# A change to a kernel

A Trainium2 kernel in Tile. Each change is traced through the code before it is run; then its result is given, and at the end why.

## The reference

~~~python
import math
import jax, jax.numpy as jnp
from jax import lax
import numpy as np
D_MODEL = 1024
BATCH = 1
SEQ = 2048
DEPTH = 1
N_META = 16
N_HEADS = 16
HEAD_DIM = 64
D_ATTN = N_HEADS * HEAD_DIM
D_CONV = D_MODEL
CONV_K = 31
Q_BLOCK = 128
LN_EPS = 1e-5
DEEPNORM_ALPHA = (2.0 * DEPTH) ** 0.25
DEEPNORM_BETA = (8.0 * DEPTH) ** -0.25
SPLITS = (D_ATTN, D_ATTN, D_ATTN,
          D_ATTN,
          D_CONV, D_CONV,
          D_CONV,
          D_MODEL, D_MODEL)
D_IN = sum(SPLITS)
kernel_name = "stickbreak_conformer_gated_hybrid"
def layer_norm(x, g, b):
    xf = x.astype(jnp.float32)
    mu = jnp.mean(xf, axis=-1, keepdims=True)
    var = jnp.mean(jnp.square(xf - mu), axis=-1, keepdims=True)
    return ((xf - mu) * lax.rsqrt(var + LN_EPS) * g.astype(jnp.float32)
            + b.astype(jnp.float32)).astype(x.dtype)
def stick_breaking_block(q_blk, k_pre, v_pre, q_start):
    nq, nk = q_blk.shape[2], k_pre.shape[2]
    z = jnp.einsum('bhqd,bhkd->bhqk', q_blk, k_pre).astype(jnp.float32) * (HEAD_DIM ** -0.5)
    q_pos = q_start + jnp.arange(nq)
    k_pos = jnp.arange(nk)
    mask = k_pos[None, :] < q_pos[:, None]
    log_beta = jax.nn.log_sigmoid(z)
    log_1m_beta = jnp.where(mask, log_beta - z, 0.0)
    csum = jnp.cumsum(log_1m_beta, axis=-1)
    suffix = csum[..., -1:] - csum
    attn = jnp.where(mask, jnp.exp(log_beta + suffix), 0.0)
    out = jnp.einsum('bhqk,bhkd->bhqd', attn, v_pre.astype(jnp.float32))
    return out.astype(q_blk.dtype)
def stick_breaking_attention(q, k, v):
    length = q.shape[2]
    bounds = [0, *range(N_META, length, Q_BLOCK), length]
    outs = []
    for lo, hi in zip(bounds[:-1], bounds[1:]):
        outs.append(stick_breaking_block(q[:, :, lo:hi], k[:, :, :hi], v[:, :, :hi], lo))
    return jnp.concatenate(outs, axis=2)
def causal_depthwise_conv(u, w, b):
    y = lax.conv_general_dilated(
        u, w[:, None, :].astype(u.dtype), window_strides=(1,), padding=[(CONV_K - 1, 0)],
        dimension_numbers=('NWC', 'WIO', 'NWC'), feature_group_count=u.shape[-1])
    return y + b
def hybrid_layer(x, w_in, dw_w, dw_b, conv_ln_g, conv_ln_b, w_attn_out, w_conv_out,
                 w_out, post_ln_g, post_ln_b):
    bsz, length, _ = x.shape
    proj = x @ w_in
    idx = np.cumsum(SPLITS)[:-1].tolist()
    q, k, v, z_a, u_c, g_c, z_c, gate_a, gate_c = jnp.split(proj, idx, axis=-1)
    def heads(t):
        return t.reshape(bsz, length, N_HEADS, HEAD_DIM).transpose(0, 2, 1, 3)
    o = stick_breaking_attention(heads(q), heads(k), heads(v))
    o = o.transpose(0, 2, 1, 3).reshape(bsz, length, D_ATTN)
    y_a = (o * jax.nn.silu(z_a)) @ w_attn_out
    u = u_c * jax.nn.sigmoid(g_c)
    c = causal_depthwise_conv(u, dw_w, dw_b)
    c = jax.nn.silu(layer_norm(c, conv_ln_g, conv_ln_b))
    y_c = (c * jax.nn.silu(z_c)) @ w_conv_out
    h = jax.nn.sigmoid(gate_a) * y_a + jax.nn.sigmoid(gate_c) * y_c
    out = h @ w_out
    return layer_norm(DEEPNORM_ALPHA * x + out, post_ln_g, post_ln_b)
def setup_inputs(seed: int = 0) -> dict:
    key = jax.random.key(seed)
    ks = jax.random.split(key, 16)
    f32 = jnp.float32
    x = jax.random.normal(ks[0], (BATCH, SEQ, D_MODEL), f32)
    meta_tokens = jax.random.normal(ks[1], (N_META, D_MODEL), f32)
    emb_ln_g = 1.0 + 0.02 * jax.random.normal(ks[2], (D_MODEL,), f32)
    emb_ln_b = 0.02 * jax.random.normal(ks[3], (D_MODEL,), f32)
    w_in = jax.random.normal(ks[4], (DEPTH, D_MODEL, D_IN), f32) * D_MODEL ** -0.5
    v_lo = 2 * D_ATTN
    col_scale = jnp.ones((D_IN,), f32).at[v_lo:v_lo + D_ATTN].set(DEEPNORM_BETA)
    w_in = w_in * col_scale
    dw_w = jax.random.normal(ks[5], (DEPTH, CONV_K, D_CONV), f32) * CONV_K ** -0.5
    dw_b = 0.02 * jax.random.normal(ks[6], (DEPTH, D_CONV), f32)
    conv_ln_g = 1.0 + 0.02 * jax.random.normal(ks[7], (DEPTH, D_CONV), f32)
    conv_ln_b = 0.02 * jax.random.normal(ks[8], (DEPTH, D_CONV), f32)
    w_attn_out = jax.random.normal(ks[9], (DEPTH, D_ATTN, D_MODEL), f32) * (D_ATTN ** -0.5 * DEEPNORM_BETA)
    w_conv_out = jax.random.normal(ks[10], (DEPTH, D_CONV, D_MODEL), f32) * (D_CONV ** -0.5 * DEEPNORM_BETA)
    w_out = jax.random.normal(ks[11], (DEPTH, D_MODEL, D_MODEL), f32) * (D_MODEL ** -0.5 * DEEPNORM_BETA)
    post_ln_g = 1.0 + 0.02 * jax.random.normal(ks[12], (DEPTH, D_MODEL), f32)
    post_ln_b = 0.02 * jax.random.normal(ks[13], (DEPTH, D_MODEL), f32)
    return {"x": x, "meta_tokens": meta_tokens, "emb_ln_g": emb_ln_g, "emb_ln_b": emb_ln_b,
            "w_in": w_in, "dw_w": dw_w, "dw_b": dw_b, "conv_ln_g": conv_ln_g,
            "conv_ln_b": conv_ln_b, "w_attn_out": w_attn_out, "w_conv_out": w_conv_out,
            "w_out": w_out, "post_ln_g": post_ln_g, "post_ln_b": post_ln_b}
def reference(x, meta_tokens, emb_ln_g, emb_ln_b, w_in, dw_w, dw_b, conv_ln_g, conv_ln_b,
              w_attn_out, w_conv_out, w_out, post_ln_g, post_ln_b):
    bsz = x.shape[0]
    meta = jnp.broadcast_to(meta_tokens.astype(x.dtype)[None], (bsz, N_META, x.shape[-1]))
    h = jnp.concatenate([meta, x], axis=1)
    h = layer_norm(h, emb_ln_g, emb_ln_b)
    for layer in range(DEPTH):
        h = hybrid_layer(h, w_in[layer], dw_w[layer], dw_b[layer], conv_ln_g[layer],
                         conv_ln_b[layer], w_attn_out[layer], w_conv_out[layer],
                         w_out[layer], post_ln_g[layer], post_ln_b[layer])
    return h[:, N_META:]
_first_inputs = setup_inputs
def setup_inputs(seed=0):
    import zlib
    import numpy as np
    out = dict(_first_inputs(seed))
    spreads = {}
    factors = {'meta_tokens': 8.0,
     'emb_ln_g': 2.777,
     'emb_ln_b': 2.991,
     'dw_b': 8.0,
     'conv_ln_g': 8.0,
     'conv_ln_b': 8.0,
     'post_ln_g': 2.891,
     'post_ln_b': 2.747}
    for name, (base, spread) in spreads.items():
        noise = np.random.default_rng([zlib.crc32(name.encode()), seed]).standard_normal(out[name].shape)
        drawn = base * np.exp(spread * noise) if base else spread * noise
        out[name] = __import__('jax').numpy.asarray(drawn.astype(out[name].dtype))
    for name, factor in factors.items():
        out[name] = (out[name] * factor).astype(out[name].dtype)
    return out
_narrow_inputs = setup_inputs
def setup_inputs(seed=0):
    out = dict(_narrow_inputs(seed))
    wider = {'conv_ln_g': 5.7, 'conv_ln_b': 5.87, 'post_ln_g': 3.25, 'post_ln_b': 3.25}
    for name, times in wider.items():
        mean = out[name].mean()
        out[name] = (mean + times * (out[name] - mean)).astype(out[name].dtype)
    return out
_drawn_inputs = setup_inputs
def setup_inputs(seed=0):
    import zlib
    import numpy as np
    out = dict(_drawn_inputs(seed))
    spreads = {}
    factors = {}
    for name, (base, spread) in spreads.items():
        noise = np.random.default_rng([zlib.crc32(name.encode()), seed]).standard_normal(out[name].shape)
        drawn = base * np.exp(spread * noise) if base else spread * noise
        out[name] = __import__('jax').numpy.asarray(drawn.astype(out[name].dtype))
    for name, factor in factors.items():
        out[name] = (out[name] * factor).astype(out[name].dtype)
    return out
~~~

## The kernel

This version passes the check below.

~~~python
from contextlib import ExitStack, contextmanager
import numpy as np
import concourse.bacc as bacc
import concourse.bass as bass
import concourse.tile as tile
from concourse import mybir
from concourse._compat import with_exitstack
from concourse.bass_utils import run_bass_kernel_spmd
from concourse.masks import make_identity
F32 = mybir.dt.float32
F32R = mybir.dt.float32r
AF = mybir.ActivationFunctionType
ALU = mybir.AluOpType
PSUM = bass.MemoryType.PSUM
DRAM = bass.MemoryType.DRAM
P = 128
D = 1024
KC = D // P
SEQ = 2048
META = 16
HALF = 1024
HD = 64
NPAIR = 8
TAPS = 31
EPS = 1e-5
ALPHA = 2.0 ** 0.25
HIGH = 4000
LOW = 4000
SCALE = HD ** -0.5
@with_exitstack
def tile_stickbreak_hybrid(ctx: ExitStack, tc: tile.TileContext, t, out: bass.AP):
    nc = tc.nc
    const = ctx.enter_context(tc.tile_pool(name="const", bufs=1))
    dram = ctx.enter_context(tc.tile_pool(name="dram", bufs=1, space=DRAM))
    wp = ctx.enter_context(tc.tile_pool(name="wp", bufs=2))
    xp = ctx.enter_context(tc.tile_pool(name="xp", bufs=1))
    sgp = ctx.enter_context(tc.tile_pool(name="sgp", bufs=2))
    psp = ctx.enter_context(tc.tile_pool(name="psp", bufs=2, space=PSUM))
    def bank(tag, bufs):
        return psp.tile([P, 512], F32, tag=tag, bufs=bufs, name="ps_" + tag)
    xn_d = dram.tile([SEQ, D], F32, name="xn_d")
    k_d = dram.tile([NPAIR, 2, P, META + HALF], F32R, name="k_d")
    v_d = dram.tile([META + SEQ, D], F32, name="v_d")
    og_d = dram.tile([D, SEQ], F32, name="og_d")
    c_d = dram.tile([D, SEQ], F32, name="c_d")
    zc_d = dram.tile([D, SEQ], F32, name="zc_d")
    ga_d = dram.tile([D, SEQ], F32, name="ga_d")
    gc_d = dram.tile([D, SEQ], F32, name="gc_d")
    h_d = dram.tile([D, SEQ], F32, name="h_d")
    ident = const.tile([P, P], F32, name="ident")
    make_identity(nc, ident)
    ones = const.tile([P, P], F32, name="ones")
    nc.vector.memset(ones, 1.0 / D)
    eps = const.tile([P, 1], F32, name="eps")
    nc.vector.memset(eps, EPS)
    dww = const.tile([P, KC, TAPS], F32, name="dww")
    vec = const.tile([P, 3, KC], F32, name="vec")
    tail = const.tile([P, KC, TAPS - 1], F32, name="tail")
    with tc.tile_pool(name="setup", bufs=1) as sp:
        rows = sp.tile([TAPS, D], F32, name="rows")
        nc.sync.dma_start(out=rows, in_=t["dw_w"][0])
        vrow = sp.tile([3 * KC, P], F32, name="vrow")
        for i, n in enumerate(("dw_b", "conv_ln_g", "conv_ln_b")):
            nc.sync.dma_start(out=vrow[i * KC:(i + 1) * KC, :],
                              in_=t[n].rearrange("o (k p) -> (o k) p", p=P))
        tp = bank("aT", 2)
        for k in range(KC):
            nc.tensor.transpose(tp[:, k * 32:k * 32 + TAPS], rows[:, k * P:(k + 1) * P], ident[0:TAPS, 0:TAPS])
        nc.vector.tensor_copy(dww, tp[:, 0:KC * 32].rearrange("p (k c) -> p k c", c=32)[:, :, 0:TAPS])
        tp = bank("aT", 2)
        nc.tensor.transpose(tp[:, 0:3 * KC], vrow, ident[0:3 * KC, 0:3 * KC])
        nc.vector.tensor_copy(vec, tp[:, 0:3 * KC].rearrange("p (a k) -> p a k", k=KC))
    @contextmanager
    def background():
        tc.cur_priority += LOW
        yield
        tc.cur_priority -= LOW
    def newton_rstd(pool, n, var, shape, eng=None):
        eng = eng or nc.vector
        ve = pool.tile(shape, F32, tag=n + "_v", name=n + "_v", bufs=1)
        nc.vector.tensor_scalar(ve, var, EPS, None, ALU.add)
        r = pool.tile(shape, F32, tag=n + "_r", name=n + "_r", bufs=1)
        nc.scalar.activation(r, ve, AF.Sqrt)
        nc.vector.reciprocal(r, r)
        q = pool.tile(shape, F32, tag=n + "_q", name=n + "_q", bufs=1)
        eng.tensor_tensor(q, r, r, ALU.mult)
        eng.tensor_tensor(q, q, ve, ALU.mult)
        nc.vector.tensor_scalar(q, q, -0.5, 1.5, ALU.mult, ALU.add)
        eng.tensor_tensor(r, r, q, ALU.mult)
        return r
    def row_stats(pool, xt, n):
        st = pool.tile([P, 2, 6], F32, tag="st", name="st", bufs=2)
        for g in range(2):
            nc.vector.bn_stats(st[0:n, g, :], xt[0:n, g * 512:(g + 1) * 512])
        mv = pool.tile([P, 2], F32, tag="mv", name="mv", bufs=2)
        nc.vector.bn_aggr(mv[0:n], st[0:n])
        ve = pool.tile([P, 1], F32, tag="rs_v", name="rs_v", bufs=2)
        nc.vector.tensor_scalar(ve[0:n], mv[0:n, 1:2], EPS, None, ALU.add)
        r = pool.tile([P, 1], F32, tag="rs_r", name="rs_r", bufs=2)
        nc.scalar.activation(r[0:n], ve[0:n], AF.Sqrt)
        nc.vector.reciprocal(r[0:n], r[0:n])
        q = pool.tile([P, 1], F32, tag="rs_q", name="rs_q", bufs=2)
        nc.vector.scalar_tensor_tensor(q[0:n], r[0:n], r[0:n], ve[0:n], ALU.mult, ALU.mult)
        nc.vector.tensor_scalar(q[0:n], q[0:n], -0.5, 1.5, ALU.mult, ALU.add)
        nc.vector.tensor_tensor(r[0:n], r[0:n], q[0:n], ALU.mult)
        return mv, r
    def bcast(pool, src, name):
        b = pool.tile([P, D], F32, tag=name, name=name, bufs=1)
        nc.sync.dma_start(out=b, in_=src.rearrange("(o d) -> o d", o=1).broadcast_to([P, D]))
        return b
    def split_w(src, shape=(KC, P)):
        raw = wp.tile([P, *shape], F32, tag="raw", name="raw")
        nc.sync.dma_start(out=raw, in_=src)
        wh = wp.tile([P, *shape], F32R, tag="wh", name="wh")
        nc.scalar.copy(wh, raw)
        wl = wp.tile([P, *shape], F32R, tag="wl", name="wl")
        nc.gpsimd.tensor_tensor(wl, raw, wh.bitcast(F32), ALU.subtract)
        return wh, wl
    w_in = t["w_in"][0].rearrange("(k p) c -> p k c", p=P)
    def w_chunk(seg, i):
        c = seg * D + i * P
        return split_w(w_in[:, :, c:c + P])
    def mm3(ps, w, xh, xl, c0, n, wk=lambda a, k: a[:, k, :]):
        wh, wl = w
        for k in range(KC):
            xhk, xlk = xh[:, k, c0:c0 + n], xl[:, k, c0:c0 + n]
            nc.tensor.matmul(ps, wk(wh, k), xhk, start=(k == 0), stop=False)
            nc.tensor.matmul(ps, wk(wh, k), xlk, start=False, stop=False)
            nc.tensor.matmul(ps, wk(wl, k), xhk, start=False, stop=(k == KC - 1))
    def alloc_x():
        xh = xp.tile([P, KC, META + HALF], F32R, tag="xh", name="xh")
        xl = xp.tile([P, KC, META + HALF], F32R, tag="xl", name="xl")
        return xh, xl
    def build_tile(pool, g, b, xh, xl, src, n, col, dst):
        xt = pool.tile([P, D], F32, tag="bx", name="bx", bufs=2)
        nc.sync.dma_start(out=xt[0:n], in_=src)
        mv, r = row_stats(pool, xt, n)
        xn = pool.tile([P, D], F32, tag="bn", name="bn", bufs=1)
        nc.vector.tensor_scalar(xn[0:n], xt[0:n], mv[0:n, 0:1], r[0:n], ALU.subtract, ALU.mult)
        nc.gpsimd.tensor_tensor(xn[0:n], xn[0:n], g[0:n], ALU.mult)
        nc.vector.tensor_tensor(xn[0:n], xn[0:n], b[0:n], ALU.add)
        if dst is not None:
            nc.sync.dma_start(out=dst, in_=xn[0:n])
        for q in range(2):
            tp = bank("aT", 2)
            for k in range(4):
                nc.tensor.transpose(tp[:, k * n:(k + 1) * n],
                                    xn[0:n, (4 * q + k) * P:(4 * q + k + 1) * P], ident[0:n, 0:n])
            tv = tp[:, 0:4 * n].rearrange("p (k c) -> p k c", c=n)
            hi = xh[:, 4 * q:4 * q + 4, col:col + n]
            nc.scalar.copy(hi, tv)
            nc.vector.tensor_tensor(xl[:, 4 * q:4 * q + 4, col:col + n], tv, hi.bitcast(F32), ALU.subtract)
    def build(pool, hf, xh, xl):
        g = bcast(pool, t["emb_ln_g"], "eg")
        b = bcast(pool, t["emb_ln_b"], "eb")
        off = META if hf == 0 else 0
        if hf == 0:
            build_tile(pool, g, b, xh, xl, t["meta_tokens"], META, 0, None)
        for i in range(HALF // P):
            r0 = hf * HALF + i * P
            build_tile(pool, g, b, xh, xl, t["x"][0, r0:r0 + P, :], P, off + i * P, xn_d[r0:r0 + P, :])
    def gate_evac(ps, i, c0, n, kind):
        sg = sgp.tile([P, 512], F32, tag="sg", name="sg")
        nc.scalar.activation(sg[:, 0:n], ps, AF.Sigmoid)
        if kind == "zc":
            nc.vector.tensor_tensor(sg[:, 0:n], ps, sg[:, 0:n], ALU.mult)
        dst = {"zc": zc_d, "ga": ga_d, "gc": gc_d}[kind]
        nc.sync.dma_start(out=dst[i * P:(i + 1) * P, c0:c0 + n], in_=sg[:, 0:n])
    SEG = {"zc": 6, "ga": 7, "gc": 8}
    def gates(hf, xh, xl, items, n=512):
        off = META if hf == 0 else 0
        for (kind, i) in items:
            w = w_chunk(SEG[kind], i)
            for c in range(0, HALF, n):
                ps = bank("mm", 2)[:, 0:n]
                mm3(ps, w, xh, xl, off + c, n)
                gate_evac(ps, i, hf * HALF + c, n, kind)
    def phase_a(hf, xh, xl, fillers):
        off = META if hf == 0 else 0
        ntok = HALF + off
        kchunks = [(0, 348), (348, 346), (694, 346)] if hf == 0 else [(0, 512), (512, 512)]
        kbase = 0 if hf == 0 else META + HALF
        nblk = 8 * (hf + 1)
        with tc.tile_pool(name=f"pa{hf}", bufs=1) as pa:
            d1 = pa.tile([P, 4 * 273], F32, name="d1")
            nc.gpsimd.memset(d1, 0.0)
            def proj_v(g):
                wv = w_in[:, :, 2 * D + g * 256:2 * D + (g + 1) * 256]
                w0 = split_w(wv[:, 0:4, :], (4, 256))
                w1 = split_w(wv[:, 4:8, :], (4, 256))
                tiles = ([(0, META, 0)] if hf == 0 else []) + [
                    (off + i * P, P, META + hf * HALF + i * P) for i in range(8)]
                for (c0, rows_, pos) in tiles:
                    ps = bank("mm", 2)[:, 0:256]
                    for k in range(KC):
                        wh, wl = (w0, w1)[k // 4]
                        a, b = xh[:, k, c0:c0 + P], xl[:, k, c0:c0 + P]
                        nc.tensor.matmul(ps, a, wh[:, k % 4, :], start=(k == 0), stop=False)
                        nc.tensor.matmul(ps, b, wh[:, k % 4, :], start=False, stop=False)
                        nc.tensor.matmul(ps, a, wl[:, k % 4, :], start=False, stop=(k == KC - 1))
                    vs = pa.tile([P, 256], F32, tag="vs", name="vs", bufs=3 - 2 * hf)
                    nc.scalar.copy(vs[0:rows_], ps[0:rows_])
                    nc.sync.dma_start(out=v_d[pos:pos + rows_, g * 256:(g + 1) * 256], in_=vs[0:rows_])
            def proj_k(p):
                w = w_chunk(1, p)
                ks = [pa.tile([P, META + HALF * (hf + 1)], F32R, tag=f"k{h}", name=f"k{h}", bufs=2) for h in range(2)]
                if hf == 1:
                    for h in range(2):
                        nc.gpsimd.dma_start(out=ks[h][:, 0:META + HALF], in_=k_d[p, h])
                for (c, n) in kchunks:
                    ps = bank("mm", 2)[:, 0:n]
                    mm3(ps, w, xh, xl, c, n)
                    for h in range(2):
                        a = slice(h * HD, (h + 1) * HD)
                        o = slice((1 - h) * HD, (2 - h) * HD)
                        dst = ks[h][:, kbase + c:kbase + c + n]
                        nc.scalar.copy(dst[a], ps[a])
                        nc.vector.tensor_tensor(dst[o], ps[a], dst[a].bitcast(F32), ALU.subtract)
                if hf == 0:
                    for h in range(2):
                        nc.sync.dma_start(out=k_d[p, h].bitcast(F32), in_=ks[h][:, 0:META + HALF].bitcast(F32))
                return ks
            def proj_q(p, ci):
                w = w_chunk(0, p)
                qs = [[pa.tile([P, 512], F32R, tag=f"q{h}{s}{ci}", name=f"q{h}{s}{ci}") for s in range(2)]
                      for h in range(2)]
                ps = bank("mm", 2)
                mm3(ps, w, xh, xl, off + ci * 512, 512)
                for h in range(2):
                    a = slice(h * HD, (h + 1) * HD)
                    o = slice((1 - h) * HD, (2 - h) * HD)
                    hi, lo = qs[h]
                    nc.scalar.copy(hi[a], ps[a])
                    nc.vector.tensor_tensor(lo[a], ps[a], hi[a].bitcast(F32), ALU.subtract)
                    nc.scalar.copy(hi[o], ps[a])
                    nc.vector.tensor_tensor(lo[o], ps[a], hi[a].bitcast(F32), ALU.subtract)
                return qs
            def proj_z(p):
                w = w_chunk(3, p)
                za = []
                for c in (0, 512):
                    ps = bank("mm", 2)
                    mm3(ps, w, xh, xl, off + c, 512)
                    sg = sgp.tile([P, 512], F32, tag="sg", name="sg")
                    nc.scalar.activation(sg, ps, AF.Sigmoid)
                    z = pa.tile([P, 512], F32, tag="za", name="za", bufs=3)
                    nc.vector.tensor_tensor(z, ps, sg, ALU.mult)
                    za.append(z)
                return za
            def load_v(p):
                vt = pa.tile([P, nblk, P], F32, tag="vt", name="vt", bufs=2)
                nc.sync.dma_start(
                    out=vt[:, 0:nblk, :],
                    in_=v_d[META:META + nblk * P, p * P:(p + 1) * P].rearrange("(b r) c -> r b c", r=P))
                vm = pa.tile([32, P], F32, tag="vm", name="vm", bufs=2)
                nc.gpsimd.memset(vm, 0.0)
                for h in range(2):
                    nc.sync.dma_start(out=vm[h * META:(h + 1) * META, h * HD:(h + 1) * HD],
                                      in_=v_d[0:META, p * P + h * HD:p * P + (h + 1) * HD])
                return vt, vm
            def attention(p, ci, ks, qs, vt, vm, za):
                for m in range(4 * hf + 2 * ci, 4 * hf + 2 * ci + 2):
                    o_ps = bank("o", 1)[:, 0:256]
                    prev = None
                    for j in range(m, -1, -1):
                        diag, low = j == m, j == 0
                        m0 = META if low else 0
                        nk = 256 + m0
                        ks0 = META + 256 * j - m0
                        f = pa.tile([P, 4 * 273], F32, tag="f", name="f", bufs=2)
                        b = pa.tile([P, 4 * 273], F32, tag="b", name="b", bufs=2)
                        f = f[:, 0:4 * (nk + 1)].rearrange("p (s c) -> p s c", s=4)
                        b = b[:, 0:4 * (nk + 1)].rearrange("p (s c) -> p s c", s=4)
                        for h in range(2):
                            z = None
                            for q in range(2):
                                if low or q == 0:
                                    z = bank("z", 3)
                                z0 = 0 if low else q * 256
                                tq = 2 * m + q - 8 * hf - 4 * ci
                                tk = slice(tq * P, (tq + 1) * P)
                                for s in range(2):
                                    nc.tensor.matmul(z[:, z0:z0 + nk], qs[h][s][:, tk], ks[h][:, ks0:ks0 + nk],
                                                     start=(s == 0), stop=(s == 1))
                                if low:
                                    nc.scalar.activation(f[:, 2 * h + q, 0:nk], z[:, 0:nk], AF.Sigmoid, scale=-SCALE)
                                    nc.scalar.activation(b[:, 2 * h + q, 0:nk], z[:, 0:nk], AF.Sigmoid, scale=SCALE)
                            if not low:
                                zv = z.rearrange("p (q c) -> p q c", q=2)
                                nc.scalar.activation(f[:, 2 * h:2 * h + 2, 0:nk], zv, AF.Sigmoid, scale=-SCALE)
                                nc.scalar.activation(b[:, 2 * h:2 * h + 2, 0:nk], zv, AF.Sigmoid, scale=SCALE)
                        nc.gpsimd.memset(f[:, :, nk:nk + 1], 0.0)
                        if diag:
                            for x, fill in ((f, 1.0), (b, 0.0)):
                                xv = x[:, :, m0:m0 + 256].rearrange("p (h q) c -> p h q c", h=2)
                                nc.gpsimd.affine_select(out=xv, in_=xv, pattern=[[0, 2], [P, 2], [-1, 256]],
                                                        compare_op=ALU.is_gt, fill=fill, base=0,
                                                        channel_multiplier=1)
                        dv = d1[:, 0:4 * (nk + 1)].rearrange("p (s c) -> p s c", s=4)
                        if diag:
                            nc.vector.memset(dv[:, :, nk:nk + 1], 1.0)
                        else:
                            if low:
                                nc.vector.memset(d1[:, 0:4 * 257].rearrange("p (s c) -> p s c", s=4)[:, :, 256:257], 0.0)
                            nc.vector.tensor_copy(dv[:, :, nk:nk + 1], prev[:, :, 0:1])
                        ff = f.rearrange("p s c -> p (s c)")[:, ::-1]
                        dd = d1[:, 0:4 * (nk + 1)][:, ::-1]
                        nc.vector.tensor_tensor_scan(ff, ff, dd, 0.0, ALU.mult, ALU.add)
                        if low:
                            nc.vector.memset(dv[:, :, nk:nk + 1], 0.0)
                        nc.vector.tensor_tensor(b[:, :, m0:nk], b[:, :, m0:nk], f[:, :, m0 + 1:nk + 1], ALU.mult)
                        if low:
                            am = pa.tile([P, 2, 32], F32, tag="am", name="am", bufs=2)
                            nc.vector.tensor_tensor(
                                am.rearrange("p q (h c) -> p h q c", h=2),
                                b[:, :, 0:META].rearrange("p (h q) c -> p h q c", h=2),
                                f[:, :, 1:META + 1].rearrange("p (h q) c -> p h q c", h=2), ALU.mult)
                        prev = f
                        aT = []
                        for h in range(2):
                            tp = bank("aT", 2)
                            for blk in range(2):
                                for q in range(2):
                                    if diag and blk > q:
                                        continue
                                    c = m0 + blk * P
                                    nc.tensor.transpose(tp[:, (2 * blk + q) * P:(2 * blk + q + 1) * P],
                                                        b[:, 2 * h + q, c:c + P], ident)
                            a = pa.tile([P, 512], F32, tag="at", name="at", bufs=4 - hf)
                            if diag:
                                nc.scalar.copy(a[:, 0:256], tp[:, 0:256])
                                nc.scalar.copy(a[:, 384:512], tp[:, 384:512])
                            else:
                                nc.scalar.copy(a, tp)
                            aT.append(a)
                        for blk in range(2):
                            q0 = P if diag and blk else 0
                            for h in range(2):
                                hs = slice(h * HD, (h + 1) * HD)
                                nc.tensor.matmul(o_ps[hs, q0:256], vt[:, 2 * j + blk, hs],
                                                 aT[h][:, blk * 256 + q0:(blk + 1) * 256],
                                                 start=(diag and blk == 0), stop=False)
                        if low:
                            tp = bank("aT", 2)
                            for q in range(2):
                                nc.tensor.transpose(tp[0:32, q * P:(q + 1) * P], am[:, q, :], ident)
                            a = pa.tile([32, 256], F32, tag="atm", name="atm", bufs=1)
                            nc.scalar.copy(a, tp[0:32, 0:256])
                            nc.tensor.matmul(o_ps, vm, a, start=False, stop=True)
                    g0 = (m % 2) * 256
                    og = pa.tile([P, 256], F32, tag="og", name="og", bufs=2)
                    nc.vector.tensor_tensor(og, o_ps, za[ci][:, g0:g0 + 256], ALU.mult)
                    nc.sync.dma_start(out=og_d[p * P:(p + 1) * P, m * 256:(m + 1) * 256], in_=og)
            def conv(i):
                wg = w_chunk(5, i)
                wu = w_chunk(4, i)
                u = pa.tile([P, TAPS - 1 + HALF], F32, tag="u", name="u", bufs=2 - hf)
                pad = TAPS - 1 - off
                if hf == 0:
                    nc.gpsimd.memset(u[:, 0:pad], 0.0)
                else:
                    nc.gpsimd.tensor_copy(u[:, 0:pad], tail[:, i, :])
                for (c, n) in kchunks:
                    ps = bank("mm", 2)[:, 0:n]
                    mm3(ps, wg, xh, xl, c, n)
                    sg = sgp.tile([P, 512], F32, tag="sg", name="sg")
                    nc.scalar.activation(sg[:, 0:n], ps, AF.Sigmoid)
                    ps = bank("mm", 2)[:, 0:n]
                    mm3(ps, wu, xh, xl, c, n)
                    nc.vector.tensor_tensor(u[:, pad + c:pad + c + n], ps, sg[:, 0:n], ALU.mult)
                if hf == 0:
                    nc.gpsimd.tensor_copy(tail[:, i, :], u[:, HALF:HALF + TAPS - 1])
                acc = pa.tile([P, HALF], F32, tag="acc", name="acc", bufs=2 - hf)
                with background():
                    nc.vector.tensor_scalar(acc, u[:, 0:HALF], dww[:, i, 0:1], vec[:, 0, i:i + 1],
                                            ALU.mult, ALU.add)
                    for k in range(1, TAPS):
                        nc.vector.scalar_tensor_tensor(acc, u[:, k:k + HALF], dww[:, i, k:k + 1], acc,
                                                       ALU.mult, ALU.add)
                    nc.sync.dma_start(out=c_d[i * P:(i + 1) * P, hf * HALF:(hf + 1) * HALF], in_=acc)
            print("free A", tc_free(tc))
            def prep(p):
                if p % 2 == 0:
                    proj_v(p // 2)
                ks = proj_k(p)
                vt, vm = load_v(p)
                za = proj_z(p)
                return ks, vt, vm, za
            cur = prep(0)
            qs = [proj_q(0, 0), proj_q(0, 1)]
            for p in range(NPAIR):
                more = p + 1 < NPAIR
                ks, vt, vm, za = cur
                with tc.high_priority(HIGH):
                    attention(p, 0, ks, qs[0], vt, vm, za)
                    attention(p, 1, ks, qs[1], vt, vm, za)
                if more:
                    cur = prep(p + 1)
                    q0 = proj_q(p + 1, 0)
                conv(p)
                gates(hf, xh, xl, fillers.get(p, []))
                if more:
                    qs = [q0, proj_q(p + 1, 1)]
    def phase_b(hf, nxt, between):
        with tc.tile_pool(name=f"pb{hf}", bufs=1) as pb:
            def small(tag, bufs=2):
                return pb.tile([P, 512], F32, tag=tag, name=tag, bufs=bufs)
            def cols(s):
                return slice(hf * HALF + s * 512, hf * HALF + (s + 1) * 512)
            def conv_norm(s):
                cs = cols(s)
                d = [small(f"d{i}", 1) for i in range(KC)]
                for i in range(KC):
                    nc.sync.dma_start(out=d[i], in_=c_d[i * P:(i + 1) * P, cs])
                acc = small("cs", 1)
                nc.vector.tensor_tensor(acc, d[0], d[1], ALU.add)
                for i in range(2, KC):
                    nc.vector.tensor_tensor(acc, acc, d[i], ALU.add)
                mu = bank("z", 3)
                nc.tensor.matmul(mu, ones, acc, start=True, stop=True)
                acc = small("cs", 1)
                for i in range(KC):
                    nc.vector.tensor_tensor(d[i], d[i], mu, ALU.subtract)
                    if i == 0:
                        nc.scalar.activation(acc, d[i], AF.Square)
                    else:
                        sq = small("sq")
                        nc.scalar.activation(sq, d[i], AF.Square)
                        nc.gpsimd.tensor_tensor(acc, acc, sq, ALU.add)
                var = bank("z", 3)
                nc.tensor.matmul(var, ones, acc, start=True, stop=True)
                ve = small("sq")
                nc.vector.tensor_scalar(ve, var, EPS, None, ALU.add)
                r = small("r", 1)
                nc.scalar.activation(r, ve, AF.Sqrt)
                nc.vector.reciprocal(r, r)
                q = small("sq")
                nc.vector.tensor_tensor(q, r, r, ALU.mult)
                nc.vector.tensor_tensor(q, q, ve, ALU.mult)
                nc.vector.tensor_scalar(q, q, -0.5, 1.5, ALU.mult, ALU.add)
                nc.vector.tensor_tensor(r, r, q, ALU.mult)
                for i in range(KC):
                    zc = small("zc")
                    nc.sync.dma_start(out=zc, in_=zc_d[i * P:(i + 1) * P, cs])
                    nc.vector.tensor_tensor(d[i], d[i], r, ALU.mult)
                    nc.vector.tensor_scalar(d[i], d[i], vec[:, 1, i:i + 1], vec[:, 2, i:i + 1], ALU.mult, ALU.add)
                    nc.gpsimd.tensor_tensor(zc, zc, d[i], ALU.mult)
                    sg = small("sq")
                    nc.scalar.activation(sg, d[i], AF.Sigmoid)
                    nc.vector.tensor_tensor(d[i], zc, sg, ALU.mult)
                return d
            def split_act(srcs=None, s=0):
                hi = [pb.tile([P, 512], F32R, tag=f"ah{k}", name=f"ah{k}") for k in range(KC)]
                lo = [pb.tile([P, 512], F32R, tag=f"al{k}", name=f"al{k}") for k in range(KC)]
                for k in range(KC):
                    if srcs is None:
                        src = small("or")
                        nc.sync.dma_start(out=src, in_=og_d[k * P:(k + 1) * P, cols(s)])
                    else:
                        src = srcs[k]
                    nc.scalar.copy(hi[k], src)
                    nc.vector.tensor_tensor(lo[k], src, hi[k].bitcast(F32), ALU.subtract)
                return hi, lo
            def branch(s, wsrc, gate_d, hi, lo, h, first):
                cs = cols(s)
                wv = wsrc[0].rearrange("(k p) c -> p k c", p=P)
                for j in range(KC):
                    wh, wl = split_w(wv[:, :, j * P:(j + 1) * P])
                    gt = small("gt")
                    nc.sync.dma_start(out=gt, in_=gate_d[j * P:(j + 1) * P, cs])
                    ps = bank("mm", 2)
                    for k in range(KC):
                        nc.tensor.matmul(ps, wh[:, k, :], hi[k], start=(k == 0), stop=False)
                        nc.tensor.matmul(ps, wh[:, k, :], lo[k], start=False, stop=False)
                        nc.tensor.matmul(ps, wl[:, k, :], hi[k], start=False, stop=(k == KC - 1))
                    if first:
                        nc.vector.tensor_tensor(h[j], ps, gt, ALU.mult)
                    else:
                        nc.vector.tensor_tensor(gt, ps, gt, ALU.mult)
                        nc.gpsimd.tensor_tensor(h[j], h[j], gt, ALU.add)
                        nc.sync.dma_start(out=h_d[j * P:(j + 1) * P, cs], in_=h[j])
            print("free B", tc_free(tc))
            d = conv_norm(0)
            between()
            for s in range(2):
                with tc.high_priority(100):
                    hi, lo = split_act(d)
                if s == 0:
                    d = conv_norm(1)
                h = [small(f"h{j}", 1) for j in range(KC)]
                branch(s, t["w_conv_out"], gc_d, hi, lo, h, True)
                hi, lo = split_act(None, s)
                branch(s, t["w_attn_out"], ga_d, hi, lo, h, False)
                if s == 0 and nxt is not None:
                    build(pb, hf + 1, *nxt())
    def load_wout():
        wh, wl = alloc_x()
        wo = t["w_out"][0]
        for k in range(KC):
            hi, lo = wh[:, k, 0:D], wl[:, k, 0:D]
            raw = wp.tile([P, D], F32, tag="raw", name="raw")
            nc.sync.dma_start(out=raw, in_=wo[k * P:(k + 1) * P, :])
            nc.scalar.copy(hi, raw)
            nc.vector.tensor_tensor(lo, raw, hi.bitcast(F32), ALU.subtract)
        return wh, wl
    def phase_c(hp, wh, wl):
        hv = h_d.rearrange("(k p) c -> p k c", p=P)
        with tc.tile_pool(name="pc", bufs=2) as pc:
            pg = bcast(pc, t["post_ln_g"][0], "pg")
            pbias = bcast(pc, t["post_ln_b"][0], "pbias")
            for g in range(SEQ // P):
                r0 = g * P
                raw = hp.tile([P, KC, P], F32, tag="hr", name="hr")
                nc.sync.dma_start(out=raw, in_=hv[:, :, r0:r0 + P])
                hi = hp.tile([P, KC, P], F32R, tag="hh", name="hh")
                nc.scalar.copy(hi, raw)
                lo = hp.tile([P, KC, P], F32R, tag="hl", name="hl")
                nc.vector.tensor_tensor(lo, raw, hi.bitcast(F32), ALU.subtract)
                xn = pc.tile([P, D], F32, tag="xn", name="xn", bufs=3)
                nc.sync.dma_start(out=xn, in_=xn_d[r0:r0 + P, :])
                y = pc.tile([P, D], F32, tag="y", name="y")
                for e in range(2):
                    ps = bank("z", 3) if e == 0 else bank("aT", 2)
                    es = slice(e * 512, (e + 1) * 512)
                    for k in range(KC):
                        a, b = hi[:, k, :], lo[:, k, :]
                        nc.tensor.matmul(ps, a, wh[:, k, es], start=(k == 0), stop=False)
                        nc.tensor.matmul(ps, b, wh[:, k, es], start=False, stop=False)
                        nc.tensor.matmul(ps, a, wl[:, k, es], start=False, stop=(k == KC - 1))
                    nc.vector.scalar_tensor_tensor(y[:, es], xn[:, es], ALPHA, ps, ALU.mult, ALU.add)
                mv, r = row_stats(pc, y, P)
                o = pc.tile([P, D], F32, tag="ot", name="ot")
                nc.vector.tensor_scalar(o, y, mv[:, 0:1], r, ALU.subtract, ALU.mult)
                eng = nc.vector if g == SEQ // P - 1 else nc.gpsimd
                eng.tensor_tensor(o, o, pg, ALU.mult)
                nc.vector.tensor_tensor(o, o, pbias, ALU.add)
                nc.sync.dma_start(out=out[0, r0:r0 + P, :], in_=o)
    nxt_x = []
    def alloc_x_next():
        nxt_x.append(alloc_x())
        return nxt_x[0]
    allg = [(k, i) for k in ("zc", "ga", "gc") for i in range(KC)]
    x0 = alloc_x()
    with tc.tile_pool(name="bld", bufs=1) as bp:
        build(bp, 0, *x0)
        gates(0, *x0, allg[0:8])
    phase_a(0, *x0, {})
    phase_b(0, alloc_x_next, lambda: gates(0, *x0, allg[8:24]))
    x1 = nxt_x[0]
    gates(1, *x1, allg[0:2])
    phase_a(1, *x1, {p: allg[2 + p:3 + p] for p in range(6)})
    hp = ctx.enter_context(tc.tile_pool(name="hp", bufs=2))
    wo = []
    def before_b1():
        gates(1, *x1, allg[8:24])
        wo.append(load_wout())
    phase_b(1, None, before_b1)
    phase_c(hp, *wo[0])
def tc_free(tc):
    from concourse.tile import free_sbuf_bytes_per_partition as g
    return g(tc)
def kernel(**inputs):
    names = ["x", "meta_tokens", "emb_ln_g", "emb_ln_b", "w_in", "dw_w", "dw_b", "conv_ln_g", "conv_ln_b",
             "w_attn_out", "w_conv_out", "w_out", "post_ln_g", "post_ln_b"]
    arrays = [np.ascontiguousarray(np.asarray(inputs[n])) for n in names]
    nc = bacc.Bacc("TRN2", target_bir_lowering=False, num_devices=1)
    aps = {n: nc.dram_tensor(n, a.shape, mybir.dt.from_np(a.dtype), kind="ExternalInput").ap()
           for n, a in zip(names, arrays)}
    out = nc.dram_tensor("out", (1, SEQ, D), F32, kind="ExternalOutput").ap()
    with tile.TileContext(nc, schedule_with_timeline_sim=True) as tc:
        tile_stickbreak_hybrid(tc, aps, out)
    res = run_bass_kernel_spmd(nc, [dict(zip(names, arrays))], core_ids=[0])
    return res.results[0]["out"]
~~~

## The check

Each version is built for the chip and then run in the instruction-level simulator with its race detector on. The run must end, and the outputs must be finite and agree with the reference within bounds. A version can fail by a data race, a semaphore race, a deadlock, NaN or inf, wrong values, a read of memory that it has not written, or a refusal by the build. The simulator fills memory that was never written with NaN and refuses most reads of bytes that still belong to an earlier tile. Tile gives a tile its slot at its first write; tiles of one tag take their slots in the order in which the code first writes them, while other ready work may be reordered; a deadlock over slots is found when the kernel is built. The race detector takes semaphore waits and drains, with what follows from them, as order. Queue order serves between TensorE's matmuls and transposes, except in the row-tile case below; on another engine it does not order a compute instruction's write after an earlier compute instruction's read, whatever the distance. It also counts as data races, when nothing orders them, two engines on one PSUM bank and 32-partition quadrant, reads included; two matmuls from different row tiles of one tiling mode into one bank and quadrant; and two Pool instructions in which different Q7 cores both read or both write the same 16 partitions, the cores being counted from each operand's start partition. A wait on an engine's compute instruction covers its earlier compute instructions. Most reads of SBUF or PSUM bytes last written under another tensor's name are refused, padding included.

## Change 1, to the kernel above

~~~diff
--- before.py
+++ after.py
@@ -56,20 +56,6 @@
     dww = const.tile([P, KC, TAPS], F32, name="dww")
     vec = const.tile([P, 3, KC], F32, name="vec")
     tail = const.tile([P, KC, TAPS - 1], F32, name="tail")
-    with tc.tile_pool(name="setup", bufs=1) as sp:
-        rows = sp.tile([TAPS, D], F32, name="rows")
-        nc.sync.dma_start(out=rows, in_=t["dw_w"][0])
-        vrow = sp.tile([3 * KC, P], F32, name="vrow")
-        for i, n in enumerate(("dw_b", "conv_ln_g", "conv_ln_b")):
-            nc.sync.dma_start(out=vrow[i * KC:(i + 1) * KC, :],
-                              in_=t[n].rearrange("o (k p) -> (o k) p", p=P))
-        tp = bank("aT", 2)
-        for k in range(KC):
-            nc.tensor.transpose(tp[:, k * 32:k * 32 + TAPS], rows[:, k * P:(k + 1) * P], ident[0:TAPS, 0:TAPS])
-        nc.vector.tensor_copy(dww, tp[:, 0:KC * 32].rearrange("p (k c) -> p k c", c=32)[:, :, 0:TAPS])
-        tp = bank("aT", 2)
-        nc.tensor.transpose(tp[:, 0:3 * KC], vrow, ident[0:3 * KC, 0:3 * KC])
-        nc.vector.tensor_copy(vec, tp[:, 0:3 * KC].rearrange("p (a k) -> p a k", k=KC))
     @contextmanager
     def background():
         tc.cur_priority += LOW
@@ -104,22 +90,27 @@
         nc.vector.tensor_scalar(q[0:n], q[0:n], -0.5, 1.5, ALU.mult, ALU.add)
         nc.vector.tensor_tensor(r[0:n], r[0:n], q[0:n], ALU.mult)
         return mv, r
+    def norm_apply(dst, src, mv, r, g, b, n=P, cols=slice(0, D)):
+        nc.vector.scalar_tensor_tensor(dst[0:n, cols], src[0:n, cols], mv[0:n, 0:1], g[0:n, cols],
+                                       ALU.subtract, ALU.mult)
+        nc.vector.scalar_tensor_tensor(dst[0:n, cols], dst[0:n, cols], r[0:n], b[0:n, cols],
+                                       ALU.mult, ALU.add)
     def bcast(pool, src, name):
         b = pool.tile([P, D], F32, tag=name, name=name, bufs=1)
         nc.sync.dma_start(out=b, in_=src.rearrange("(o d) -> o d", o=1).broadcast_to([P, D]))
         return b
-    def split_w(src, shape=(KC, P)):
+    def split_w(src, shape=(KC, P), pool=None, bufs=2):
         raw = wp.tile([P, *shape], F32, tag="raw", name="raw")
         nc.sync.dma_start(out=raw, in_=src)
-        wh = wp.tile([P, *shape], F32R, tag="wh", name="wh")
+        wh = (pool or wp).tile([P, *shape], F32R, tag="wh", name="wh", bufs=bufs)
         nc.scalar.copy(wh, raw)
-        wl = wp.tile([P, *shape], F32R, tag="wl", name="wl")
+        wl = (pool or wp).tile([P, *shape], F32R, tag="wl", name="wl", bufs=bufs)
         nc.gpsimd.tensor_tensor(wl, raw, wh.bitcast(F32), ALU.subtract)
         return wh, wl
     w_in = t["w_in"][0].rearrange("(k p) c -> p k c", p=P)
-    def w_chunk(seg, i):
+    def w_chunk(seg, i, **kw):
         c = seg * D + i * P
-        return split_w(w_in[:, :, c:c + P])
+        return split_w(w_in[:, :, c:c + P], **kw)
     def mm3(ps, w, xh, xl, c0, n, wk=lambda a, k: a[:, k, :]):
         wh, wl = w
         for k in range(KC):
@@ -127,18 +118,31 @@
             nc.tensor.matmul(ps, wk(wh, k), xhk, start=(k == 0), stop=False)
             nc.tensor.matmul(ps, wk(wh, k), xlk, start=False, stop=False)
             nc.tensor.matmul(ps, wk(wl, k), xhk, start=False, stop=(k == KC - 1))
+    def setup():
+        with tc.tile_pool(name="setup", bufs=1) as sp:
+            rows = sp.tile([TAPS, D], F32, name="rows")
+            nc.sync.dma_start(out=rows, in_=t["dw_w"][0])
+            vrow = sp.tile([3 * KC, P], F32, name="vrow")
+            for i, n in enumerate(("dw_b", "conv_ln_g", "conv_ln_b")):
+                nc.sync.dma_start(out=vrow[i * KC:(i + 1) * KC, :],
+                                  in_=t[n].rearrange("o (k p) -> (o k) p", p=P))
+            tp = bank("aT", 2)
+            for k in range(KC):
+                nc.tensor.transpose(tp[:, k * 32:k * 32 + TAPS], rows[:, k * P:(k + 1) * P], ident[0:TAPS, 0:TAPS])
+            nc.vector.tensor_copy(dww, tp[:, 0:KC * 32].rearrange("p (k c) -> p k c", c=32)[:, :, 0:TAPS])
+            tp = bank("aT", 2)
+            nc.tensor.transpose(tp[:, 0:3 * KC], vrow, ident[0:3 * KC, 0:3 * KC])
+            nc.vector.tensor_copy(vec, tp[:, 0:3 * KC].rearrange("p (a k) -> p a k", k=KC))
     def alloc_x():
         xh = xp.tile([P, KC, META + HALF], F32R, tag="xh", name="xh")
         xl = xp.tile([P, KC, META + HALF], F32R, tag="xl", name="xl")
         return xh, xl
-    def build_tile(pool, g, b, xh, xl, src, n, col, dst):
-        xt = pool.tile([P, D], F32, tag="bx", name="bx", bufs=2)
+    def build_tile(pool, g, b, xh, xl, src, n, col, dst, xbufs):
+        xt = pool.tile([P, D], F32, tag="bx", name="bx", bufs=xbufs)
         nc.sync.dma_start(out=xt[0:n], in_=src)
         mv, r = row_stats(pool, xt, n)
-        xn = pool.tile([P, D], F32, tag="bn", name="bn", bufs=1)
-        nc.vector.tensor_scalar(xn[0:n], xt[0:n], mv[0:n, 0:1], r[0:n], ALU.subtract, ALU.mult)
-        nc.gpsimd.tensor_tensor(xn[0:n], xn[0:n], g[0:n], ALU.mult)
-        nc.vector.tensor_tensor(xn[0:n], xn[0:n], b[0:n], ALU.add)
+        xn = xt
+        norm_apply(xn, xt, mv, r, g, b, n)
         if dst is not None:
             nc.sync.dma_start(out=dst, in_=xn[0:n])
         for q in range(2):
@@ -150,15 +154,15 @@
             hi = xh[:, 4 * q:4 * q + 4, col:col + n]
             nc.scalar.copy(hi, tv)
             nc.vector.tensor_tensor(xl[:, 4 * q:4 * q + 4, col:col + n], tv, hi.bitcast(F32), ALU.subtract)
-    def build(pool, hf, xh, xl):
+    def build(pool, hf, xh, xl, xbufs=3):
         g = bcast(pool, t["emb_ln_g"], "eg")
         b = bcast(pool, t["emb_ln_b"], "eb")
         off = META if hf == 0 else 0
-        if hf == 0:
-            build_tile(pool, g, b, xh, xl, t["meta_tokens"], META, 0, None)
         for i in range(HALF // P):
             r0 = hf * HALF + i * P
-            build_tile(pool, g, b, xh, xl, t["x"][0, r0:r0 + P, :], P, off + i * P, xn_d[r0:r0 + P, :])
+            build_tile(pool, g, b, xh, xl, t["x"][0, r0:r0 + P, :], P, off + i * P, xn_d[r0:r0 + P, :], xbufs)
+        if hf == 0:
+            build_tile(pool, g, b, xh, xl, t["meta_tokens"], META, 0, None, xbufs)
     def gate_evac(ps, i, c0, n, kind):
         sg = sgp.tile([P, 512], F32, tag="sg", name="sg")
         nc.scalar.activation(sg[:, 0:n], ps, AF.Sigmoid)
@@ -175,6 +179,13 @@
                 ps = bank("mm", 2)[:, 0:n]
                 mm3(ps, w, xh, xl, off + c, n)
                 gate_evac(ps, i, hf * HALF + c, n, kind)
+    def first_gates(pool, xh, xl, items, n=256):
+        ws = [w_chunk(SEG[kind], i, pool=pool, bufs=len(items)) for kind, i in items]
+        for c in range(0, HALF, n):
+            for (kind, i), w in zip(items, ws):
+                ps = bank("mm", 2)[:, 0:n]
+                mm3(ps, w, xh, xl, META + c, n)
+                gate_evac(ps, i, c, n, kind)
     def phase_a(hf, xh, xl, fillers):
         off = META if hf == 0 else 0
         ntok = HALF + off
@@ -378,7 +389,6 @@
                         nc.vector.scalar_tensor_tensor(acc, u[:, k:k + HALF], dww[:, i, k:k + 1], acc,
                                                        ALU.mult, ALU.add)
                     nc.sync.dma_start(out=c_d[i * P:(i + 1) * P, hf * HALF:(hf + 1) * HALF], in_=acc)
-            print("free A", tc_free(tc))
             def prep(p):
                 if p % 2 == 0:
                     proj_v(p // 2)
@@ -479,7 +489,6 @@
                         nc.vector.tensor_tensor(gt, ps, gt, ALU.mult)
                         nc.gpsimd.tensor_tensor(h[j], h[j], gt, ALU.add)
                         nc.sync.dma_start(out=h_d[j * P:(j + 1) * P, cs], in_=h[j])
-            print("free B", tc_free(tc))
             d = conv_norm(0)
             between()
             for s in range(2):
@@ -505,6 +514,7 @@
         return wh, wl
     def phase_c(hp, wh, wl):
         hv = h_d.rearrange("(k p) c -> p k c", p=P)
+        banks = [("z", 3), ("aT", 2), ("z", 3), ("aT", 2), ("z", 3), ("o", 1), ("mm", 2), ("mm", 2)]
         with tc.tile_pool(name="pc", bufs=2) as pc:
             pg = bcast(pc, t["post_ln_g"][0], "pg")
             pbias = bcast(pc, t["post_ln_b"][0], "pbias")
@@ -520,7 +530,7 @@
                 nc.sync.dma_start(out=xn, in_=xn_d[r0:r0 + P, :])
                 y = pc.tile([P, D], F32, tag="y", name="y")
                 for e in range(2):
-                    ps = bank("z", 3) if e == 0 else bank("aT", 2)
+                    ps = bank(*banks[(2 * g + e) % 8])
                     es = slice(e * 512, (e + 1) * 512)
                     for k in range(KC):
                         a, b = hi[:, k, :], lo[:, k, :]
@@ -530,22 +540,24 @@
                     nc.vector.scalar_tensor_tensor(y[:, es], xn[:, es], ALPHA, ps, ALU.mult, ALU.add)
                 mv, r = row_stats(pc, y, P)
                 o = pc.tile([P, D], F32, tag="ot", name="ot")
-                nc.vector.tensor_scalar(o, y, mv[:, 0:1], r, ALU.subtract, ALU.mult)
-                eng = nc.vector if g == SEQ // P - 1 else nc.gpsimd
-                eng.tensor_tensor(o, o, pg, ALU.mult)
-                nc.vector.tensor_tensor(o, o, pbias, ALU.add)
-                nc.sync.dma_start(out=out[0, r0:r0 + P, :], in_=o)
+                for e in range(2):
+                    cs = slice(e * 512, (e + 1) * 512)
+                    norm_apply(o, y, mv, r, pg, pbias, P, cs)
+                    nc.sync.dma_start(out=out[0, r0:r0 + P, cs], in_=o[:, cs])
     nxt_x = []
     def alloc_x_next():
         nxt_x.append(alloc_x())
         return nxt_x[0]
     allg = [(k, i) for k in ("zc", "ga", "gc") for i in range(KC)]
     x0 = alloc_x()
+    order0 = allg[8:24]
+    NF = 6
     with tc.tile_pool(name="bld", bufs=1) as bp:
-        build(bp, 0, *x0)
-        gates(0, *x0, allg[0:8])
-    phase_a(0, *x0, {})
-    phase_b(0, alloc_x_next, lambda: gates(0, *x0, allg[8:24]))
+        build(bp, 0, *x0, xbufs=4)
+        first_gates(bp, *x0, order0[0:NF])
+        setup()
+    phase_a(0, *x0, {p: allg[p:p + 1] for p in range(NPAIR)})
+    phase_b(0, alloc_x_next, lambda: gates(0, *x0, order0[NF:]))
     x1 = nxt_x[0]
     gates(1, *x1, allg[0:2])
     phase_a(1, *x1, {p: allg[2 + p:3 + p] for p in range(6)})
@@ -556,9 +568,6 @@
         wo.append(load_wout())
     phase_b(1, None, before_b1)
     phase_c(hp, *wo[0])
-def tc_free(tc):
-    from concourse.tile import free_sbuf_bytes_per_partition as g
-    return g(tc)
 def kernel(**inputs):
     names = ["x", "meta_tokens", "emb_ln_g", "emb_ln_b", "w_in", "dw_w", "dw_b", "conv_ln_g", "conv_ln_b",
              "w_attn_out", "w_conv_out", "w_out", "post_ln_g", "post_ln_b"]
~~~

### Trace

1. The diff, hunk by hunk.
 - The inline `setup` block (writes `dww`, `vec`; two `aT` banks) moves into `setup()`, called after `first_gates`.
 - New `norm_apply`: two `scalar_tensor_tensor` on VectorE.
 - `split_w`/`w_chunk` take `pool` and `bufs` for tags `wh`, `wl`; `raw` stays in `wp`.
 - `build_tile`: tag `bn` goes, `xn = xt`, `bx` has `xbufs` slots. `build`: the meta tile moves last.
 - New `first_gates`: six weight pairs held, chunks of 256.
 - `phase_c`: eight-entry `banks` list over the four PSUM tags; final norm and store in two 512-column halves.
 - Order of gate items for half 0 changes; `tc_free` and its two prints go.

2. `norm_apply` arithmetic. The kernel's own `scalar_tensor_tensor(acc, u[...], dww[...], acc, ALU.mult, ALU.add)` fixes the form as (in0 op0 scalar) op1 in1. The first call gives (src − mean)·g, the second (that)·r + b. Multiplication by g before r is the same value up to rounding. The scalars are `mv[0:n, 0:1]` and `r[0:n]`, both [n,1] fp32 in SBUF; the tensor inputs all start at partition 0, so the Trainium skill's warning about two SBUF inputs starting in different quadrants does not arise. Legal and right.

3. In-place use in `build_tile`: does the first call's write to `xt` race `bn_stats`, which read it on the same engine? The first call reads `r`, last written by `nc.vector.tensor_tensor(r[0:n], r[0:n], q[0:n], ALU.mult)`, which itself follows `bn_stats`, `bn_aggr`, the Sqrt on ScalarE and the reciprocal. The Trainium skill says VectorE's DRAIN alone does not make a same-engine read-after-write safe, so that read needs a wait, which Tile emits from the RAW dependency. A wait on that instruction covers the earlier `bn_stats`. The second call reads what the first wrote, again a tracked RAW. The element-by-element overlap is exact (same addresses), not shifted. Closed by the read of `r`.

4. Slots of `bx`. Half 0: nine tiles, four slots. Tile 0 takes slot 0; tile 4 takes it again after tile 0's DMA to `xn_d` and eight transposes. The ninth tile is meta with n = 16: writes rows 0..15 and reads rows 0..15 only (`xn[0:n]`, `ident[0:n, 0:n]`), so no stale rows are met. Half 1 in `phase_b(0)`: eight tiles, three slots. No later tile is needed to free an earlier one: the release needs only the transposes and the store, whose `aT` banks are freed by the copies to `xh` and `xl`. No cycle.

5. Meta moved last: who reads columns 0..15 of `xh`? `first_gates` reads `META + c` for c = 0, 256, 512, 768, that is columns 16..271 first and 784..1039 last. Those columns are written by tiles 0,1 and 6,7 (`off + i * P`). The first readers of 0..15 are `proj_v` (`xh[:, k, 0:128]`) and `proj_k` chunk (0,348), both in `phase_a`, after `build`. Closed.

6. `first_gates` weights. `order0[0:6]` is ga 0..5. Each `w_chunk` writes `wh` and `wl` in `bp`, six slots per tag for six tiles, so none is reused while the four c passes still read it. `raw` turns over in two `wp` slots, released by the `scalar.copy` and the Pool subtract alone, so the third load does not wait on a matmul. GpSimd reads only SBUF here. `ps` uses `mm` with two slots, 24 tiles, each freed by the Sigmoid in `gate_evac`; kind is "ga", so no product is needed. Output is `ga_d[i*128.., c:c+256]`; four chunks cover 0..1023. No hold cycle.

7. Space in the `bld` stage, per partition: `wp` 3·2·4096 = 24576; `xp` 2·33280 = 66560; `sgp` 4096; `bld` has `bx` 16384, `eg`/`eb` 8192, `wh`/`wl` 49152, plus small statistics; `setup` 4096 + 512; const about 3.1 KB. The sum is near 177 KB against about 208 KiB usable. In `phase_b(0)`, `bx` at 3 replaces `bx` 2 + `bn` 1: unchanged. `wp` still gets 2 slots for `wh`/`wl` by the default. PSUM stays at 2+2+3+1 = 8 banks, since every tag keeps its count. Fits.

8. `setup()` moved: are `dww` and `vec` read before their write? `dww` and `vec` are first read in `conv(0)` in `phase_a(0)`, then `vec` in `conv_norm`. `setup()` is traced before `phase_a`. Nothing in `build` or `first_gates` uses either. `ident` is made earlier. Its strided copy reads `[:, :, 0:TAPS]` of 32-wide groups, skipping the unwritten column 31 of each. Its transposes all start at partition 0, so one row-tile position per bank. Closed.

9. Gate coverage, half 0. zc: `{p: allg[p:p+1] for p in range(NPAIR)}` gives zc 0..7, one after each `conv(p)`, p = 0, 4, 7 giving zc 0, 4, 7. `conv_norm(0)` in `phase_b(0)` comes after all eight and reads `zc_d` columns 0..511; `conv_norm(1)` reads 512..1023; both are written by `range(0, 1024, 512)`. ga: 0..5 from `first_gates`; `order0[6:]` supplies ga 6, 7 and gc 0..7 in `between()`, before the first `branch`. All 24 items appear exactly once. Half 1 is unchanged. Nothing unwritten is read from `ga_d`, `gc_d` or `zc_d`.

10. Lifetime of `x0`. The last use is `between()`, which is before `alloc_x_next` and the first write of `x1`. The fillers in `phase_a(0)` read `x0` earlier still. They use `wp`, `mm` and `sg`; the evacuation's Sigmoid and product are not under `background()`, so `sg` and `mm` are freed without waiting on the low-priority conv chain. Closed.

11. `phase_c` banks: (2g+e) mod 8 for g = 0..3 gives z,aT | z,aT | z,o | mm,mm. Per four rows that is z 3, aT 2, o 1, mm 2, exactly the slots. Each accumulation begins with `start=(k == 0)`; the Trainium skill states that `first_mm` clears the whole bank's bits over the written quadrants, so the earlier contents of `o` or `mm` cannot leak in. Each `ps` is a whole bank of its own, freed by the `y` instruction.
 Could g = 3's `mm` tiles stall against `branch` of s = 1? They are behind its `mm` tiles in tag order, but `branch` needs nothing that `phase_c` holds: its weights come from `wp`, its acts and gates from `pb`. The wait is one-way. For g = 15 the pair is mm, mm; it frees normally.

12. Halved store. Half e = 0 writes `o[:, 0:512]` and stores it; half e = 1 writes columns 512..1023, disjoint from the DMA in flight. `y`, `mv`, `r` are not overwritten between the halves (`mv`, `r` have two slots, first written again in the next g and released by both halves). `out` columns 0..511 and 512..1023 are both written for 16 row groups. The reuse of `ot` at g+2 waits for both DMAs. Closed.

13. Names: `(pool or wp)` relies on a pool object being truthy, which the printed lines do not define; ordinary objects are. `SEG`, `w_chunk` and `gate_evac` are defined when `first_gates` is called. No remaining caller of `tc_free`.

14. Weighing. No fault was found. The riskiest new access is the in-place write of `xt` after `bn_stats` on one engine; the wait for `r` orders it. Next is the `mm`/`o` reuse in `phase_c`, where the wait runs one way only. The remaining doubt is an unforeseen slot cycle in the builder's schedule. The forecast is a pass.

Verdict before the run: it passes the check (chance of passing: 90 in 100).

### Result

The version passed the check.

## Why change 1 passed

A near version produced NaN or inf:

~~~text
NonfiniteError: zc_d_77 has 65536 nan elements, 100%
~~~

From that version to this one:

~~~diff
--- before.py
+++ after.py
@@ -551,5 +551,5 @@
     allg = [(k, i) for k in ("zc", "ga", "gc") for i in range(KC)]
     x0 = alloc_x()
-    order0 = [g for g in allg if g[0] != "zc"] + allg[0:8]
+    order0 = allg[8:24]
     NF = 6
     with tc.tile_pool(name="bld", bufs=1) as bp:
@@ -557,6 +557,6 @@
         first_gates(bp, *x0, order0[0:NF])
         setup()
-    phase_a(0, *x0, {})
-    phase_b(0, alloc_x_next, lambda: gates(0, *x0, order0[NF:24]))
+    phase_a(0, *x0, {p: allg[p:p + 1] for p in range(NPAIR)})
+    phase_b(0, alloc_x_next, lambda: gates(0, *x0, order0[NF:]))
     x1 = nxt_x[0]
     gates(1, *x1, allg[0:2])
~~~

The easiest break is the order of the `zc` gates against their reader. `phase_b(0)` calls `d = conv_norm(0)` and only then `between()`. `conv_norm(0)` loads `zc_d[i * P:(i + 1) * P, cs]`, so all eight `zc` chunks must be written in code placed earlier.

In the near version `order0` put `allg[0:8]`, the `zc` items, last. `phase_a(0, *x0, {})` had no fillers, and `order0[NF:24]` ran inside `between()`. The load therefore came before any write of `zc_d`. The message fits: 65536 elements is 128 × 512, one such load, 100% NaN. It names `zc_d_77` but not the reader; `conv_norm(0)` is the likely one.

This version passes `{p: allg[p:p + 1] for p in range(NPAIR)}` to `phase_a(0)`, which writes `zc` 0 to 7 over all 1024 columns of the half. `order0 = allg[8:24]` leaves only `ga` and `gc`, whose first readers are the `branch` calls after `between()`. In the kernel before the change, `gates(0, *x0, allg[0:8])` in the `bld` block protected the same load.

The rule comes from the check and the code: the simulator fills never-written memory with NaN, and a write traced after a read cannot supply it.

On a chip. No chip run of this version is shown, and a pass in the simulator leaves that open.

The trace in hindsight. The forecast was right. Step 9 decided it: it found all eight `zc` items written before `conv_norm(0)`, the very order the near version broke.

Step 3 is false at "The first call reads `r`". The first `scalar_tensor_tensor` in `norm_apply` takes `mv[0:n, 0:1]` and `g`; only the second takes `r[0:n]`. The in-place write of `xt` is ordered after `bn_stats` through `mv`: `bn_aggr` writes `mv` after reading `st`, and a wait on it covers the earlier `bn_stats`.

Step 14 repeats the error in "the wait for `r` orders it"; it is the wait for `mv`.

Step 13 rested on a guess that a pool object is truthy. The pass agrees with that guess, and it settles step 14's doubt about a slot cycle.

To carry over. When work that fills a DRAM buffer is moved between phases or into a callback, find the buffer's first reader in code order and check that every chunk it loads is written before that line.
